# A change to a kernel

A Trainium2 kernel in Tile. Each change is traced through the code before it is run; then its result is given, and at the end why.

## The inputs

From the reference program:

~~~python
D_MODEL = 1024
BATCH = 1
SEQ = 512
DEPTH = 1
HG_HEADS = 4
HG_DK = 128
HG_DV = 128
HG_WIDTH = HG_HEADS * HG_DK
HG_CHUNK = 64
DA_HEADS = 4
DA_HEAD = 64
DA_VDIM = 2 * DA_HEAD
DA_QK_WIDTH = DA_HEADS * 2 * DA_HEAD
DA_WIDTH = DA_HEADS * DA_VDIM
Q_BLOCK = 128
ROPE_THETA = 10000.0
N_GROUPS = 4
EXPERTS_PER_GROUP = 8
N_EXPERTS = N_GROUPS * EXPERTS_PER_GROUP
TOP_K = 2
D_FF_EXPERT = 512
MOE_BLOCK = 128
EPS = 1e-6
IN_COLS = 4 * HG_WIDTH + 2 * DA_QK_WIDTH + DA_WIDTH + 2 * D_MODEL
N_MEM = 256
RMS_EPS = 1e-6
RW_HEADS = 8
RW_HEAD_DIM = 64
RW_WIDTH = RW_HEADS * RW_HEAD_DIM
RW_DECAY_LORA = 64
RW_AAA_LORA = 64
RW_GATE_LORA = 128
RW_GN_EPS = 64e-5
DSA_HEADS = 8
DSA_HEAD_DIM = 64
DSA_WIDTH = DSA_HEADS * DSA_HEAD_DIM
DSA_KV_RANK = 128
IDX_HEADS = 4
IDX_DIM = 64
IDX_TOPK_MAX = 256
X_HEADS = 4
X_HEAD_DIM = 256
X_WIDTH = X_HEADS * X_HEAD_DIM
N_EXPERTS_2 = N_GROUPS * EXPERTS_PER_GROUP
TOP_K_INNER = 2
D_EXPERT = 512
MOE_BLOCK_2 = 256
RW_COLS = sum(RW_SIZES)
def setup_inputs(seed=0):
    out = dict(first_inputs(seed))
    for name, value in second_inputs(seed + 1).items():
        if name != "x":
            out[name + "_2"] = value
    return out
def setup_inputs(seed=0):
    import zlib
    import numpy as np
    out = dict(_drawn_inputs(seed))
    spreads = {}
    factors = {'rw_w2_2': 5.525,
     'rw_a0_2': 3.102,
     'rw_k_k_2': 4.039,
     'rw_k_a_2': 3.235,
     'rw_ln_w_2': 3.67,
     'rw_ln_b_2': 5.35,
     'kv_norm_2': 5.374,
     'b_gate_2': 8.0,
     'norm_cross_2': 6.153,
     'norm_mem_2': 7.185,
     'b_router_g_2': 50.6,
     'b_router_e_2': 31.152,
     'norm_final_2': 7.755,
     'norm_ffn_2': 8.0}
    for name, (base, spread) in spreads.items():
        noise = np.random.default_rng([zlib.crc32(name.encode()), seed]).standard_normal(out[name].shape)
        drawn = base * np.exp(spread * noise) if base else spread * noise
        out[name] = jnp.asarray(drawn.astype(out[name].dtype))
    for name, factor in factors.items():
        out[name] = (out[name] * factor).astype(out[name].dtype)
    return out
~~~

## The kernel

This version passes the check below. Parts that the changes do not touch are left out, as marked.

~~~python
from contextlib import ExitStack
import itertools
import math
import numpy as np
import concourse.bass as bass
import concourse.tile as tile
from concourse import mybir
import concourse._compat as _compat
def _quiet(msg, *args, **kwargs):
    pass
_compat.warn_once_per_call_stack = _quiet
_compat.log.warn_once_per_call_stack = _quiet
# ... lines 13 to 18 left out
BF = mybir.dt.bfloat16
# ... lines 20 to 23 left out
AX = mybir.AxisListType
PSUM = bass.MemoryType.PSUM
T = 512
# ... lines 27 to 52 left out
def halves(w, a, b):
# ... lines 54 to 56 left out
        self.parts, self.at, self.n = [], {}, 0
    def add(self, name, a):
        self.at[name] = (self.n, a.shape[1])
# ... lines 60 to 62 left out
        return np.ascontiguousarray(np.concatenate(self.parts, axis=1), dtype=np.float32)
def prep(inp):
# ... lines 65 to 117 left out
    cs = np.cos(ang).astype(np.float32)
# ... lines 119 to 141 left out
class Net:
    def __init__(self, tc, ins, out, at, dump=None):
        self.tc, self.nc, self.I, self.out, self.at = tc, tc.nc, ins, out, at
        self.dump = dump or {}
        self.es = ExitStack()
        self.pinned, self.late, self.moe_pool = False, None, None
        self.todo, self.ready, self.cur, self.rest, self.bufs = [], [], [], [], {}
# ... lines 149 to 152 left out
    def split(self, hi, lo, src, scale=None, lo_eng=None):
        self.nc.scalar.activation(hi, src, AF.Copy)
        (lo_eng or self.nc.vector).tensor_sub(lo, src, hi.bitcast(F32))
    def mm3(self, out, l, r, start, stop):
        mm = self.mm
        mm(out, l[0], r[0], start=start, stop=False)
        mm(out, l[0], r[1], start=False, stop=False)
        mm(out, l[1], r[0], start=False, stop=stop)
    def pin(self, i):
        if self.pinned:
            self.tc.keep_in_program_order(i)
    def mm(self, *a, **k):
        self.pin(self.nc.tensor.matmul(*a, **k))
# ... lines 166 to 188 left out
    def bank(self, tag, shape=(128, 512), bufs=1, dt=F32):
        if tag == "a":
            self.nbank = (self.nbank + 1) % len(self.bset)
            tag, bufs = self.bset[self.nbank], 1
        return self.ps.tile(list(shape), dt, name="ps_" + tag, tag=tag, bufs=bufs)
    def banks(self, *tags):
        self.bset, self.nbank = tags, -1
# ... lines 196 to 209 left out
    def sqrt_table(self):
        self.tc.keep_in_program_order(self.nc.scalar.activation(self.nq[:, 2, 0:1], self.eps, AF.Sqrt))
# ... lines 212 to 225 left out
    def _norm_tp(self, xs, gain, hi, lo):
        nc = self.nc
        w = len(xs) * 128
        banks = [self.bank(c + str(i)) for c in "da" for i in range(4)]
        for t, x in enumerate(xs):
            for k, b in enumerate(banks):
                nc.tensor.transpose(b[:, t * 128:(t + 1) * 128], x[:, k * 128:(k + 1) * 128], self.c("ident"))
# ... lines 233 to 248 left out
                    self.nc.tensor.transpose(o, x, self.c("ident"))
                else:
                    self.nc.tensor.matmul(o, x, self.c("ident"), start=True, stop=True)
        return b
    def wslot(self, src, pool, tag="wslot", n=None):
        k = src.shape[1] // 512
        t = pool.tile([128, k, 512], F32, name="wslot", tag=tag, bufs=self.bufs.get((pool, tag)))
# ... lines 256 to 274 left out
    def next(self):
        self.ahead(1)
        return self.ready.pop(0)
# ... lines 278 to 283 left out
        for _ in self.dense_steps(*a, **k):
            pass
    def dense_steps(self, nk, act, mode, evac, wk, split_bufs=4, nt=4, pre="d", pool=()):
        nc = self.nc
        banks = [self.bank(pre + str(j)) for j in range(4 if mode == "T" else nt)]
# ... lines 289 to 305 left out
    def dense256(self, nk, act, evac, wk, split_bufs, tags):
        banks = [self.bank(t) for t in tags]
# ... lines 308 to 319 left out
    def dense1(self, rings, late):
        tc, nc, I = self.tc, self.nc, self.I
# ... lines 322 to 324 left out
        B = ex.enter_context(tc.tile_pool(name="d1b", bufs=1, side="right"))
# ... lines 326 to 343 left out
        ident = self.c("ident")
        hT = [A.tile([128, 8, 512], F32R, name="hT%d" % i) for i in range(2)]
# ... lines 346 to 388 left out
        nc.vector.reduce_sum(lm[:, 0:2], lt, axis=AX.X)
# ... lines 390 to 410 left out
        nc.vector.tensor_copy(idb, ident)
        qkT = big("C", (128, 2, 4, 512))
        ss = A.tile([128, 4, 2, 8], F32, name="da_ss")
        for t in range(4):
            sq = k4([128, 1024])
            nc.gpsimd.tensor_mul(sq, raw[:, t, :], raw[:, t, :])
            nc.vector.reduce_sum(ss[:, t], sq.rearrange("p (i h d) -> p i h d", i=2, h=8), axis=AX.X)
        nc.scalar.activation(ss, ss, AF.Sqrt, scale=1.0 / 64, bias=self.eps)
        rr = A.tile([128, 4, 2, 8], F32, name="da_rr")
        nc.vector.reciprocal(rr, ss)
        for t in range(4):
# ... lines 422 to 425 left out
            for i in range(2):
                nc.vector.tensor_mul(a[:, i], nv[:, i], cc[:, t, i][:, None, :].broadcast_to([128, 8, 64]))
                for s in range(2):
                    d0 = slice(s * 32, s * 32 + 32)
                    d1 = slice(32 - s * 32, 64 - s * 32)
# ... lines 431 to 433 left out
            for i in range(2):
                b = self.bank("a")
                for h in range(4):
                    nc.tensor.transpose(b[:, h * 128:(h + 1) * 128],
                                        a[:, i, 2 * h:2 * h + 2, :].rearrange("p h d -> p (h d)"), ident)
                nc.scalar.activation(qkT[:, i, :, t * 128:(t + 1) * 128], b.rearrange("p (h n) -> p h n", h=4), AF.Copy)
        for h in range(4):
            vh = dv[:, :, h * 128:(h + 1) * 128]
            aT = B.tile([128, 4, 512], F32, name="aT", bufs=2)
            for i in range(4):
                n = (i + 1) * 128
                qs = slice(i * 128, n)
                st = wk.tile([128, 8], F32, name="da_st", bufs=4)
                ps = []
                for m in range(2):
                    r = slice(m * 64, (m + 1) * 64)
# ... lines 450 to 452 left out
                    nc.vector.reduce_max(st[:, m:m + 1], b[:, :n], axis=AX.X)
                    nc.vector.tensor_scalar(st[:, 2 + m:3 + m], st[:, m:m + 1], -0.125, None, op0=ALU.mult)
                    pe = k3([128, 512])
                    nc.scalar.activation(pe[:, :n], b[:, :n], AF.Exp, scale=0.125, bias=st[:, 2 + m:3 + m],
                                         accum_out=st[:, 4 + m:5 + m])
                    ps.append(pe)
# ... lines 459 to 462 left out
                b = self.bank("a2")
                for j in range(i + 1):
                    nc.tensor.transpose(b[:, j * 128:(j + 1) * 128], ps[0][:, j * 128:(j + 1) * 128], ident)
                nc.scalar.activation(aT[:, :i + 1, qs], b[:, :n].rearrange("p (j q) -> p j q", q=128), AF.Copy)
            b = self.bank("a2")
# ... lines 468 to 470 left out
        self.banks("a0", "a1", "a2")
# ... lines 472 to 479 left out
        nc.scalar.activation(r, b, AF.Sqrt, scale=1.0 / 128, bias=self.eps)
# ... lines 481 to 488 left out
        dense(8, hT, "T", lambda j, b: nc.scalar.activation(th[:, j, :], b, AF.Tanh, scale=0.5))
        hq = big("E")
        dense(8, hT, "T", lambda j, b: nc.scalar.activation(hq[:, j, :], b, AF.Copy))
        hv = big("F")
        dense(8, hT, "N", lambda j, b: nc.scalar.activation(hv[:, j, :], b, AF.Copy))
        self.banks("a3")
# ... lines 495 to 510 left out
        for h in range(4):
# ... lines 512 to 520 left out
            nc.scalar.activation(dr, dr, AF.Exp, scale=-1.0)
            nc.gpsimd.tensor_mul(krel[:, h, :], kk[:, h, :], dr)
            nc.scalar.activation(de, de, AF.Exp, scale=-1.0)
# ... lines 524 to 529 left out
        S = B.tile([128, 4, 128], F32, name="hgS", bufs=2)
        nc.vector.memset(S, 0.0)
        for m in range(4):
            tok = slice(m * 128, (m + 1) * 128)
            b = self.bank("a", (128, 4, 64))
            for h in range(4):
                for p in range(2):
                    c = slice(m * 128 + p * 64, m * 128 + p * 64 + 64)
# ... lines 538 to 541 left out
            for h in range(4):
                nc.tensor.transpose(b[:, h, :], kend[:, h, tok], ident)
            ke = k2([128, 4, 128])
            nc.scalar.activation(ke, b, AF.Copy)
            for p in range(2):
                r = slice(p * 64, (p + 1) * 64)
                c = slice(m * 128 + p * 64, m * 128 + p * 64 + 64)
                So = S
                if 2 * m + p < 7:
# ... lines 551 to 553 left out
                    S = B.tile([128, 4, 128], F32, name="hgS", bufs=2)
                    for h in range(4):
                        nc.vector.scalar_tensor_tensor(S[:, h, :], So[:, h, :], eend[:, h, 2 * m + p:2 * m + p + 1],
# ... lines 557 to 564 left out
        def out_norm(o, gcol, out):
# ... lines 566 to 571 left out
            nc.scalar.activation(r, b, AF.Sqrt, scale=1.0 / 128, bias=self.eps)
            nc.vector.reciprocal(r, r)
            for h in range(4):
                b = self.tok_spread(r, 2 * h, 1)
                nc.vector.scalar_tensor_tensor(out(h), o(h), gcol, b, op0=ALU.mult, op1=ALU.mult)
        out_norm(lambda h: oT[:, h, :], gh[:, 0:1], lambda h: oT[:, h, :])
        gt = {}
        def gate(i):
            gt[i] = big("gt%d" % i)
            dense(8, hT, "T", lambda j, b: nc.scalar.activation(gt[i][:, j, :], b, AF.Tanh, scale=0.5))
# ... lines 582 to 584 left out
        def ev_og(j, b):
            s = k2([128, 512])
            nc.scalar.activation(s, b, AF.Tanh, scale=0.5)
# ... lines 588 to 590 left out
        dense(8, hT, "T", ev_og)
        mx = [A.tile([128, 8, 512], F32R, name="hT%d" % i, tag="hT%d" % i) for i in range(2)]
# ... lines 593 to 598 left out
        for i in range(2):
            def ev_hg(j, b, i=i):
# ... lines 601 to 604 left out
                nc.scalar.activation(mx[0][:, c, :], t, AF.Copy, scale=0.5)
# ... lines 606 to 621 left out
    def route_load(self, pool, wr_d, br_d, gain_d):
# ... lines 623 to 627 left out
        self.gain = pool.tile([128, 8], F32, name="gain")
        self.rs = pool.tile([128, 4, 5], F32, name="rs")
        nc.scalar.dma_start(self.gain, gain_d)
# ... lines 631 to 633 left out
        self.oneb = pool.tile([128, 128], BF, name="oneb")
        nc.vector.memset(self.oneb, 1.0)
        nc.vector.tensor_tensor(self.wr, self.wr, self.gain[:, :, None].broadcast_to([128, 8, 36]), op=ALU.mult)
    def warm(self, tag, n, x):
        b = self.bank(tag, (128, 64))
        for _ in range(n):
            self.mm(b, self.oneb, x[:, 0:64], start=True, stop=True)
    def route_half(self, i, tmp):
        nc = self.nc
        if i == 0:
            self.lps = self.bank("a3", (128, 4, 36))
            self.banks("a0", "a1", "a2")
        if i:
            xl = self.late.tile([128, 4, 512], F32, name="xl", tag="xg")
        for t in range(4):
            b = self.bank("a")
            for k in range(4):
                c = i * 512 + k * 128
                nc.tensor.transpose(b[:, k * 128:(k + 1) * 128], self.acc[:, t, c:c + 128], self.c("ident"))
# ... lines 653 to 657 left out
            for k in range(4):
                nc.tensor.matmul(self.lps[:, t, :], x[:, k * 128:(k + 1) * 128], self.wr[:, 4 * i + k, :],
                                 start=(i == 0 and t == 0 and k == 0), stop=(i == 1 and t == 3 and k == 3),
                                 skip_group_check=True)
# ... lines 662 to 664 left out
        if i:
            for t in range(4):
                nc.scalar.activation(rs[:, t, 3:4], rs[:, t, 1:2], AF.Sqrt, scale=1.0 / D, bias=rs[:, t, 2:3])
            nc.vector.reciprocal(rs[:, :, 4], rs[:, :, 3])
            self.warm("d1", 150, self.oneb)
# ... lines 670 to 672 left out
    def moe(self, W, ring, memory=False, after=None):
        tc, nc = self.tc, self.nc
        es = ExitStack()
        L = es.enter_context(tc.tile_pool(name="moe", bufs=1))
        self.moe_pool = es.enter_context(tc.tile_pool(name="ringm", bufs=NM))
        acc, cm, br, rs, lps, gain = self.acc, self.cm, self.br, self.rs, self.lps, self.gain
        cget = lambda nm: self.col(cm, "constsm", nm)
        ident, iota, pidx = self.c("ident"), cget("iota"), cget("pidx")
        tri = L.tile([128, 128], BF, name="tri")
        nc.vector.tensor_copy(tri, cget("tri"))
        oneb = self.oneb
        onec = L.tile([128, 2], F32, name="onec")
        nc.vector.memset(onec, 1.0)
        xgs = lambda: self.late.tile([128, 8, 256], F32, name="xg", tag="xg")
        yys = lambda: self.late.tile([128, 2, D], F32R, name="yy", tag="yy", bufs=1)
        xs = [L.tile([128, 4, D], F32R, name="xs%d" % i) for i in range(2)]
        for t in range(4):
            r = rs[:, t, 4:5]
            if t < 2:
                nc.scalar.activation(xs[0][:, t, :], acc[:, t, :], AF.Copy, scale=r)
                nc.vector.scalar_tensor_tensor(xs[1][:, t, :], acc[:, t, :], r, xs[0][:, t, :].bitcast(F32),
                                               op0=ALU.mult, op1=ALU.subtract)
            else:
                x = L.tile([128, D], F32, name="xn", tag="krow")
                nc.scalar.activation(x, acc[:, t, :], AF.Copy, scale=r)
# ... lines 698 to 724 left out
        M = L.tile([128, 4, 2, 32], F32, name="M", tag="s1")
# ... lines 726 to 729 left out
        rps = self.bank("d2", (128, 5, 32))
        for t in range(4):
            for u in range(t):
                nc.tensor.matmul(rps[:, t, :], oneb, C[:, u, :], start=(u == 0), stop=False)
            nc.tensor.matmul(rps[:, t, :], tri, C[:, t, :], start=(t == 0), stop=True)
        for u in range(4):
            nc.tensor.matmul(rps[:, 4, :], oneb, C[:, u, :], start=(u == 0), stop=(u == 3))
        self.warm("d1", 80, C.rearrange("p t e -> p (t e)"))
# ... lines 738 to 740 left out
        nc.vector.reduce_sum(rk[:, 0], mt, axis=AX.X)
# ... lines 742 to 745 left out
        nc.vector.reduce_sum(rk[:, 1].rearrange("p t j -> p (t j)"), q7, axis=AX.X)
        key = L.tile([128, 4, 2], F32, name="key")
        nc.vector.scalar_tensor_tensor(key, mf[:, :, 0:2], 64.0, rk[:, 0], op0=ALU.mult, op1=ALU.add)
        nc.vector.scalar_tensor_tensor(key, rk[:, 1], 1984.0, key, op0=ALU.mult, op1=ALU.add)
# ... lines 750 to 752 left out
        gm = L.tile([128, 4, 32, 2], F32R, name="gm")
        def weights():
            g2 = L.tile([128, 4, 4], F32, name="ge2")
            nc.vector.tensor_tensor(g2, lg[:, :, 0:4], mv[:, 0, :, 0:1].broadcast_to([128, 4, 4]), op=ALU.subtract)
            nc.scalar.activation(g2, g2, AF.Exp)
            gw = L.tile([128, 8, 4], F32, name="gw")
            nc.vector.reduce_sum(gw[:, 0, :], g2, axis=AX.X)
            nc.vector.reciprocal(gw[:, 1, :], gw[:, 0, :])
            nc.vector.tensor_sub(gw[:, 2, :], mv[:, 1, :, 1], mv[:, 1, :, 0])
            nc.scalar.activation(gw[:, 3, :], gw[:, 2, :], AF.Exp)
            nc.vector.tensor_scalar(gw[:, 4, :], gw[:, 3, :], 1.0, None, op0=ALU.add)
            nc.vector.reciprocal(gw[:, 5, :], gw[:, 4, :])
            nc.vector.tensor_mul(G[:, :, 0], gw[:, 1, :], gw[:, 5, :])
            nc.vector.tensor_mul(G[:, :, 1], G[:, :, 0], gw[:, 3, :])
            nc.vector.tensor_tensor(mt, M, G[:, :, :, None].broadcast_to([128, 4, 2, 32]), op=ALU.mult)
            nc.vector.tensor_add(M[:, :, 0, :], mt[:, :, 0, :], mt[:, :, 1, :])
# ... lines 769 to 841 stand in the diff
        def extra():
            sid = L.tile([128, 1], F32, name="x_sid")
            nc.vector.memset(sid, -1.0)
            n = nc.values_load(exi[0:1, 16:17], min_val=0, max_val=15)
            with tc.For_i(0, n):
                e = nc.values_load(exi[0:1, 0:1], min_val=0, max_val=31)
                io = L.tile([128, 128], F32, name="x_io", tag="s1")
                nc.vector.memset(io, -1.0)
                nc.vector.tensor_scalar(io[:, 0:64], iota[:, 0:64], xt[:, 1, 0:1], None, op0=ALU.add)
                nc.vector.tensor_add(sid[0:64], pidx[0:64], xt[0:64, 1, 0:1])
                oh = L.tile([128, 4, 256], F32R, name="oh")
                og = L.tile([128, 2, 128], F32, name="x_og", tag="hidT")
                bg = self.bank("d2", (128, 2))
                for t in range(4):
                    nc.vector.tensor_scalar(oh[:, t, 0:128], io, key[:, t, 0:1], None, op0=ALU.is_equal)
                    nc.vector.scalar_tensor_tensor(oh[:, t, 0:128], io, key[:, t, 1:2], oh[:, t, 0:128].bitcast(F32),
                                                   op0=ALU.is_equal, op1=ALU.add)
                    for j in range(2):
                        nc.vector.tensor_scalar(og[:, j, :], io, key[:, t, j:j + 1], G[:, t, j:j + 1],
                                                op0=ALU.is_equal, op1=ALU.mult)
                    nc.vector.tensor_add(og[:, 0, :], og[:, 0, :], og[:, 1, :])
                    nc.tensor.matmul(bg, og[:, 0, :], onec, start=(t == 0), stop=(t == 3))
                gc = L.tile([128, 1], F32, name="gc", bufs=4)
                nc.vector.tensor_copy(gc, bg[:, 0:1])
                xg = xgs()
                gather(oh, 128, xg)
                ws = {}
                def w(i):
# ... lines 870 to 876 stand in the diff
                nc.vector.tensor_copy(xt[:, 3, 0:15], xt[:, 0, 1:16])
                nc.vector.tensor_copy(xt[:, 0, 0:15], xt[:, 3, 0:15])
                nc.vector.tensor_copy(exi[:, 0:15], xt[:, 3, 0:15])
        def keys_values():
            m32 = xgs()
            nc.scalar.dma_start(m32, self.memd)
            ms = [yys().rearrange("p i (k n) -> p (i k n)", k=4),
                  self.late.tile([128, 4, 512], F32R, name="ms", tag="wslot", bufs=3)
                  .rearrange("p k n -> p (k n)")]
            mm = [m.rearrange("p (i k n) -> p i k n", i=2, k=4) for m in ms]
            mh, ml = [m[:, 0] for m in mm], [m[:, 1] for m in mm]
            for g in range(2):
                for q in range(2):
                    c = slice(2 * q, 2 * q + 2)
                    self.split(mh[g][:, c, :], ml[g][:, c, :], m32[:, 4 * g + 2 * q:4 * g + 2 * q + 2, :])
            self.kvd = self.dram.tile([2, 2, 128, 4, 256], F32, name="kvd")
            wo = L.tile([128, 4, 256], F32R, name="oh")
            for v in range(2):
                for i in range(2):
                    banks = [self.bank("a") for _ in range(2)]
                    for k in range(8):
# ... lines 898 to 900 left out
                        else:
                            wh = L.tile([128, 512], F32R, name="S")
                            wl = L.tile([128, 512], F32R, name="s1")
                        with tc.high_priority():
                            self.split(wh, wl, raw)
                        ah, al = mh[k // 4][:, k % 4, :], ml[k // 4][:, k % 4, :]
                        for j in range(2 if v else 4):
                            c = slice(j * 128, (j + 1) * 128)
                            if v:
                                out, l, r = banks[j], (ah[:, c], al[:, c]), (wh, wl)
# ... lines 911 to 919 stand in the diff
                    nc.scalar.dma_start(self.kvd[v, i], o)
        krow = L.tile([128, 2, 512], F32, name="krow", tag="krow")
        gcs = []
        def blocks():
            ex = L.tile([128, 4, 32], F32, name="ex")
            e7 = L.tile([128, 32, 16], F32, name="e7", tag="oh")
            nc.vector.tensor_tensor(e7[:, :, 0:7], cnt[:, :, None].broadcast_to([128, 32, 7]),
                                    m64[:, None, :].broadcast_to([128, 32, 7]), op=ALU.is_gt)
            nc.vector.reduce_sum(ex[:, 0, :], e7[:, :, 0:7], axis=AX.X)
# ... lines 929 to 935 left out
            nc.vector.reduce_sum(xt[:, 0, :], e8, axis=AX.X)
            nc.vector.tensor_tensor(e8, e8, ex[:, 0, None, :].broadcast_to([128, 16, 32]), op=ALU.mult)
            nc.vector.reduce_sum(xt[:, 1, :], e8, axis=AX.X)
# ... lines 939 to 944 left out
            nc.vector.tensor_copy(exi[:, 16:17], ex[:, 2, 31:32])
            return xt, exi
        def onehot(p):
            kq = L.tile([128, 4, 2], F32, name="kq", bufs=2)
            nc.vector.tensor_scalar(kq, key, -128.0 * p, None, op0=ALU.add)
            oh = L.tile([128, 4, 256], F32R, name="oh")
            for t in range(4):
                nc.vector.tensor_scalar(oh[:, t, :], iota[:, 0:256], kq[:, t, 0:1], None, op0=ALU.is_equal)
# ... lines 953 to 988 stand in the diff
                    while (i, e) not in ws:
                        n = len(ws)
# ... lines 991 to 1022 stand in the diff
    def pairs(self, W):
        a = [W[2 * p + e, i] for p in range(16) for i in range(6) for e in range(2)]
        return a[:-2] + [(x, 256) for x in a[-2:]]
    def dense2(self):
        tc, nc, I = self.tc, self.nc, self.I
        es = ExitStack()
        A = es.enter_context(tc.tile_pool(name="d2a", bufs=1))
        wk = es.enter_context(tc.tile_pool(name="d2w", bufs=1))
        self.plan(halves(I["wd2"], 0, 27), [], [(es.enter_context(tc.tile_pool(name="ring2", bufs=2)), "wslot")])
        k2 = lambda shape, dt=F32: wk.tile(shape, dt, name="k2", bufs=4)
        k3 = lambda shape, dt=F32: wk.tile(shape, dt, name="k3", bufs=3)
        big = lambda tag, shape=(128, 4, 512), dt=F32: A.tile(list(shape), dt, name=tag, tag=tag)
        dense = lambda nk, act, mode, evac, pre="d", pool=(): self.dense(nk, act, mode, evac, wk, split_bufs=3, pre=pre, pool=pool)
        ident = self.c("ident")
# ... lines 1037 to 1044 left out
        hT = [big("hT%d" % i, (128, 8, 512), F32R) for i in range(2)]
        xn = big("X2", (128, 4, D))
        self._norm4([xn[:, t, :] for t in range(4)])
        self._norm_tp([xn[:, t, :] for t in range(4)], col("norm_mix_2"), hT[0], hT[1])
# ... lines 1049 to 1064 left out
        def shifted(dst, b, j):
            nc.scalar.activation(dst, b, AF.Copy, scale=omu[:, j:j + 1])
# ... lines 1067 to 1073 left out
        xg = A.tile([128, 512], F32, name="xg")
        def ev_misc(j, b):
            if j < 2:
                shifted((xw, xg)[j], b, 12 + j)
            else:
                nc.scalar.activation(qix[:, j - 2, :], b, AF.Copy)
        dense(8, hT, "T", ev_misc)
        rr, kr, vr = big("r"), big("k"), big("v")
        dense(8, hT, "T", lambda j, b: shifted(kr[:, j, :], b, 4 + j))
# ... lines 1083 to 1088 left out
        hs = A.tile([128, 4, 8], F32, name="hs")
        pair = bd64[:, 0:128:64]
        bn = self.bank("a", (128, 4, 8))
        for p in range(4):
            sq = k2([128, 512])
            nc.scalar.activation(sq, kr[:, p, :], AF.Square, scale=col("rw_k_k_2")[:, p:p + 1])
            self.tok_sums(bn, sq, 2 * p, pair)
        nc.scalar.activation(hs, bn, AF.Sqrt)
        nc.vector.tensor_scalar(hs, hs, 1e-12, 2.0, op0=ALU.max, op1=ALU.mult)
        nc.vector.reciprocal(hs, hs)
        nc.scalar.activation(xw[0:64], xw[0:64], AF.Tanh)
        nc.scalar.activation(xg, xg, AF.Tanh, scale=0.5)
# ... lines 1101 to 1104 left out
        for p in range(4):
            pc = slice(p * 128, (p + 1) * 128)
# ... lines 1107 to 1109 left out
            nc.scalar.activation(ld, b, AF.Tanh, scale=0.5, bias=hw0[:, p:p + 1])
# ... lines 1111 to 1113 left out
            nc.scalar.activation(th, b, AF.Tanh, scale=0.5, bias=ha0[:, p:p + 1])
# ... lines 1115 to 1120 left out
            nc.scalar.activation(cum, cum, AF.Exp, scale=-1.0)
            b = self.tok_spread(hs, 2 * p, 2)
# ... lines 1123 to 1135 left out
        def gram(m, x):
            bs = [self.bank("a", (128, 2, 4, 64)) for _ in range(2)]
            for u in range(2):
                c = 2 * m + u
                for q in range(4):
                    for hp in range(2):
                        r = slice(hp * 64, hp * 64 + 64)
# ... lines 1143 to 1145 left out
            y = slice(x * 64, x * 64 + 64)
# ... lines 1147 to 1158 left out
        Lsy, Xs = big("S", (128, 32, 32)), big("qT", (128, 2, 32, 32))
# ... lines 1160 to 1173 left out
        dense(8, hT, "T", lambda j, b: shifted(rr[:, j, :], b, j), pool=range(0, 8))
        dense(8, hT, "T", lambda j, b: shifted(vr[:, j, :], b, 8 + j), pool=range(0, 8))
        nc.vector.tensor_scalar(xg, xg, 0.5, 0.5, op0=ALU.mult, op1=ALU.add)
        for p in range(4):
            pc = slice(p * 128, (p + 1) * 128)
# ... lines 1179 to 1183 left out
            for m in range(4):
                nc.tensor.transpose(b[:, m, :], vr[:, p, m * 128:(m + 1) * 128], ident)
            for u in range(2):
                r = slice(u * 64, u * 64 + 64)
# ... lines 1188 to 1194 left out
        for p in range(4):
            for j in range(2):
# ... lines 1197 to 1200 left out
                for i in range(4):
                    nc.tensor.transpose(b[:, i, :], sp[:, i, :], ident)
# ... lines 1203 to 1205 left out
        def ev_ck(j, b):
# ... lines 1207 to 1211 left out
            nc.scalar.activation(wT, b[64:68], AF.Copy, scale=1.0 / 16)
        self.dense256(8, hT, ev_ck, wk, 3, ("d0", "d1"))
        b = self.bank("a")
        for t in range(4):
            nc.tensor.transpose(b[:, t * 128:(t + 1) * 128], lT[:, t * 128:(t + 1) * 128], ident)
        nc.scalar.activation(ckw.rearrange("p t n -> p (t n)"), b, AF.Copy)
        b = self.bank("a", (128, 4, 4))
        for t in range(4):
            nc.tensor.transpose(b[:, t, :], wT[:, t * 128:(t + 1) * 128], ident[64:68, 64:68])
# ... lines 1221 to 1224 left out
        nc.vector.tensor_copy(idb, ident)
# ... lines 1226 to 1230 left out
        def scores():
            for i in range(1, 4):
                n = (i + 1) * 128
                sc = scs[i]
                for h in range(4):
                    r = slice((h % 2) * 64, (h % 2) * 64 + 64)
                    b = self.bank("a")
                    self.mm(b[:, :n], qix[r, h // 2, i * 128:n], kix[r, :n], start=True, stop=True)
# ... lines 1239 to 1245 left out
                    if h % 2:
                        yield
        def select():
            for i in range(1, 4):
# ... lines 1250 to 1253 left out
                for _ in range(16):
                    self.pin(nc.vector.max(m8, sc[:, :n]))
                    self.pin(nc.vector.match_replace(sc[:, :n], m8, sc[:, :n], -3.0e38))
                    yield
# ... lines 1258 to 1272 left out
        query = self.dense_steps(8, hT, "T", lambda j, b: nc.scalar.activation(qT[:, j, :], b, AF.Copy), wk, split_bufs=3,
                                 pool=range(8))
        def some(it, n):
            for _ in range(n):
                next(it, None)
        def cross1(m, u):
            w = (1 - u) * 64
            lo, up = slice(w, w + 32), slice(w + 32, w + 64)
            b = self.bank("a", (128, 8, 32))
            for h in range(8):
                self.mm(b[up, h, :], GG[m // 2][lo, m % 2 * 2 + u, h, 32:64], Zt[lo, m, h, 0:32], start=True, stop=True,
                        tile_position=(w, w + 32))
            vt = k2([128, 8, 32])
            nc.scalar.activation(vt[up], b[up], AF.Copy)
            return vt
        def cross2(m, u, vt):
            w = (1 - u) * 64
            lo, up = slice(w, w + 32), slice(w + 32, w + 64)
            b = self.bank("a", (128, 8, 32))
            for h in range(8):
                self.mm(b[lo, h, :], vt[up, h, :], Z[up, m, h, 32:64], start=True, stop=True, tile_position=(w + 32, w))
            nc.vector.tensor_copy(Z[lo, m, :, 32:64], b[lo])
        some(query, 0)
        self.pinned = True
        for _ in scores():
# ... lines 1298 to 1306 left out
        self.pinned = False
        for _ in query:
            pass
        cs = A.tile([128, 2, 4], F32, name="cs")
        sq = k3([128, 512])
        for t in range(4):
            nc.scalar.activation(sq[:, 0:128], ckw[:, t, :], AF.Square, accum_out=cs[:, 0, t:t + 1])
        nc.scalar.activation(cs[:, 0, :], cs[:, 0, :], AF.Sqrt, scale=1.0 / 128, bias=self.eps)
        nc.vector.reciprocal(cs[:, 1, :], cs[:, 0, :])
        for t in range(4):
            nc.vector.scalar_tensor_tensor(cN[:, t, :], ckw[:, t, :], cs[:, 1, t:t + 1], kvn, op0=ALU.mult, op1=ALU.mult)
        b = self.bank("a")
        for t in range(4):
            nc.tensor.transpose(b[:, t * 128:(t + 1) * 128], cN[:, t, :], ident)
        nc.scalar.activation(cT, b, AF.Copy)
        gt = [big("pT"), Zt.rearrange("p m h n -> p (m h n)").rearrange("p (j t) -> p j t", j=4)]
        def ev_g(i, j, b):
            nc.scalar.activation(gt[i][:, j, :], b, AF.Tanh, scale=0.5, bias=hbg[:, 4 * i + j:4 * i + j + 1])
        def others():
            for i in range(2):
                yield from self.dense_steps(8, hT, "T", lambda j, b: ev_g(i, j, b), wk, split_bufs=3)
        others, select = others(), select()
        S = big("S", (128, 2, 4, 128))
        nc.gpsimd.memset(S, 0.0)
        self.pinned = True
        for c in range(8):
            m, u = divmod(c, 2)
            rv, r = slice(u * 64, u * 64 + 64), slice(64 - u * 64, 128 - u * 64)
            Gc, Xc = GG[c // 4][:, c % 4], BKt[c // 4][:, c % 4]
            So, Sn = S[:, c % 2], S[:, 1 - c % 2]
            b = self.bank("a", (128, 8, 64))
            for h in range(8):
                self.mm(b[r, h, :], Gc[rv, h, 0:64], VU[rv, c, h * 64:(h + 1) * 64], start=(h == 0), stop=False,
                                 skip_group_check=True)
            if c:
                for q in range(4):
                    self.mm(b[r, 2 * q:2 * q + 2, :].rearrange("p h n -> p (h n)"), AR[:, q, c, 0, :], So[:, q, :],
                                     start=False, stop=False, skip_group_check=True)
# ... lines 1345 to 1348 left out
            for h in range(8):
                self.mm(b[r, h, :], Z[r, m, h, :], R[r, h, :], start=True, stop=True)
# ... lines 1351 to 1353 left out
            if c < 7:
                if c:
                    for e in range(2):
                        x = slice(e * 64, e * 64 + 64)
                        nc.gpsimd.tensor_tensor(Sn[x, :, x], So[x, :, x], Pc[x, :, c:c + 1].broadcast_to([64, 4, 64]),
                                                op=ALU.mult)
                for h in range(8):
                    o = bs[(h % 2) * 64:(h % 2) * 64 + 64, h // 2, :]
                    self.mm(o, Xc[:, h * 64:(h + 1) * 64], VU[:, c, h * 64:(h + 1) * 64], start=True, stop=True)
                for e in range(2):
                    x = slice(e * 64, e * 64 + 64)
                    if c:
                        self.pin(nc.vector.tensor_add(Sn[x, :, x], Sn[x, :, x], bs[x]))
# ... lines 1367 to 1369 left out
            for h in range(8):
                o = yp[(h % 2) * 64:(h % 2) * 64 + 64, h // 2, :]
                self.mm(o, VU[:, c, h * 64:(h + 1) * 64], Gc[:, h, 64:128], start=(h < 2), stop=False,
                                 skip_group_check=True)
            if c:
                for q in range(4):
                    self.mm(yp[:, q, :], So[:, q, :], AR[:, q, c, 1, :], start=False, stop=False,
                                     skip_group_check=True)
# ... lines 1378 to 1380 left out
        self.pinned = False
        for _ in select:
            pass
# ... lines 1384 to 1390 left out
        gs = A.tile([128, 4, 8], F32, name="gs", tag="hs")
# ... lines 1392 to 1400 left out
        nc.scalar.activation(gs, bn, AF.Sqrt, scale=1.0 / 64, bias=e64)
        nc.vector.reciprocal(gs, gs)
        for p in range(4):
# ... lines 1404 to 1409 left out
            nc.tensor.matmul(b, g2w[:, p * 128:(p + 1) * 128], xg, start=True, stop=True)
# ... lines 1411 to 1413 left out
        for _ in others:
# ... lines 1415 to 1493 left out
    def cross(self, rings, late):
        tc, nc, I = self.tc, self.nc, self.I
# ... lines 1496 to 1499 left out
        B = ex.enter_context(tc.tile_pool(name="xb", bufs=1, side="right"))
        k2 = lambda shape: A.tile(shape, F32, name="k2", bufs=4)
        ident = self.c("ident")
# ... lines 1503 to 1506 left out
        hT = [A.tile([128, 8, 512], F32R, name="hT0"), B.tile([128, 8, 512], F32R, name="hT1")]
# ... lines 1508 to 1512 left out
        for i in range(2):
# ... lines 1514 to 1522 left out
            oT.append(A.tile([128, 2, 4, 512], F32R, name="oT%d" % i, tag="hT0" if i else "oT"))
# ... lines 1524 to 1567 left out
        tc, nc, I = self.tc, self.nc, self.I
# ... lines 1569 to 1579 left out
def net(tc, I, out, at, dump=None):
    N = Net(tc, I, out, at, dump)
    N.persistent()
    def rings(es, n, table, name, first, mid=[]):
        pre = es.enter_context(tc.tile_pool(name="route", bufs=1, side="right"))
# ... lines 1585 to 1590 left out
        z, yy, xg, m = ("late", "wslot"), ("late", "yy"), ("late", "xg"), ("moe", "wslot")
# ... lines 1592 to 1600 left out
    def late(es):
        N.late = es.enter_context(tc.tile_pool(name="late", bufs=2, side="right"))
        N.bufs = {(N.late, "wslot"): 3, (N.late, "yy"): 1}
# ... lines 1604 to 1627 left out
    at = A.pop("_at")
    nc = _bacc.Bacc("TRN2", target_bir_lowering=False, num_devices=1)
    I = {}
# ... lines 1631 to 1634 left out
        I[name] = nc.dram_tensor("in_%s_dram" % name, a.shape, mybir.dt.from_np(a.dtype), kind="ExternalInput").ap()
# ... lines 1636 to 1640 left out
~~~

## The check

Each version is built for the chip and then run in the instruction-level simulator with its race detector on. The run must end, and the outputs must be finite and agree with the reference within bounds. A version can fail by a data race, a semaphore race, a deadlock, NaN or inf, wrong values, a read of memory that it has not written, or a refusal by the build. The simulator fills memory that was never written with NaN and refuses most reads of bytes that still belong to an earlier tile. Tile gives a tile its slot at its first write; tiles of one tag take their slots in the order in which the code first writes them, while other ready work may be reordered; a deadlock over slots is found when the kernel is built.

## Change 1, to the kernel above

~~~diff
--- before.py
+++ after.py
@@ -769,73 +769,68 @@
             self.split(gm[:, :, :, 0], gm[:, :, :, 1], M[:, :, 0, :])
         def gather(oh, n, xg, ks=range(8)):
             for k in ks:
-                b = self.bank(("d3", "a3")[k % 2])
+                b = self.bank("a")
                 for t in range(4):
                     for i in range(2):
                         self.mm(b[:, :n], xs[i][:, t, k * 128:(k + 1) * 128], oh[:, t, :n],
                                 start=(t == 0 and i == 0), stop=(t == 3 and i == 1))
-                if k % 2 == 0:
-                    nc.scalar.activation(xg[:, k, :n], b[:, :n], AF.Copy, scale=gain[:, k:k + 1])
-                else:
-                    nc.vector.tensor_scalar(xg[:, k, :n], b[:, :n], gain[:, k:k + 1], None, op0=ALU.mult)
+                nc.scalar.activation(xg[:, k, :n], b[:, :n], AF.Copy, scale=gain[:, k:k + 1])
         def scat(sid):
             S = L.tile([128, 512], F32R, name="S")
             nc.vector.tensor_scalar(S, krow[:, 0, :], sid, None, op0=ALU.is_equal)
             nc.vector.scalar_tensor_tensor(S, krow[:, 1, :], sid, S.bitcast(F32), op0=ALU.is_equal, op1=ALU.add)
             return S
-        def ffn(xg, c0, halves, rest, first=None, fill=lambda i: None, done=lambda t, c: None, last=False):
-            m = 128 // len(halves)
+        def up(xg, c0, ws, last=False):
+            m = 128 // len(ws)
             hb = []
             for j in range(2):
                 b = self.bank("d%d" % j)
                 for k in range(8):
-                    if first and j == 0:
-                        self.pinned = True
-                        first(k)
-                    if j and k >= 1:
-                        self.pinned = False
                     if last and k % 4 == 0 and (j or k):
-                        self.pinned = True
-                        self.warm("d3", 50, self.oneb)
-                        self.pinned = False
-                    for e, w in enumerate(halves):
+                        self.warm("d2", 50, self.oneb)
+                    for e, w in enumerate(ws):
                         r = slice(e * m, e * m + m)
                         self.mm(b[r, :], xg[:, k, c0 + e * m:c0 + e * m + m], w(2 * j + k // 4)[:, k % 4, :],
                                 start=(k == 0), stop=(k == 7))
                 hb.append(b)
-            gcol, S = rest()
-            fill(0)
             s1 = L.tile([128, 512], F32, name="s1")
             nc.scalar.activation(s1, hb[0], AF.Silu)
             nc.vector.tensor_mul(s1, hb[1], s1)
+            return s1
+        def turned(s1):
             b = self.bank("d2", (128, 4, 128))
             for f in range(4):
-                nc.tensor.transpose(b[:, f, :], s1[:, f * 128:(f + 1) * 128], ident)
+                self.pin(nc.tensor.transpose(b[:, f, :], s1[:, f * 128:(f + 1) * 128], ident))
             hT = L.tile([128, 4, 128], F32, name="hidT")
             nc.scalar.activation(hT, b, AF.Copy)
-            fill(1)
+            return hT
+        def runs(last):
+            x = (0, 512, 768, 1024) if last else (0, 512, 1024)
+            return [slice(*x) for x in zip(x, x[1:])]
+        def down(hT, ws, gcol, last=False):
+            m = 128 // len(ws)
             yy = yys()
             y = [yy[:, i, :] for i in range(2)]
-            runs = (0, 512, 768, 1024) if last else (0, 512, 1024)
-            cs = [slice(*x) for x in zip(runs, runs[1:])]
-            for n, c in enumerate(cs):
+            for c in runs(last):
                 b = self.bank("a")[:, :c.stop - c.start]
                 for f in range(4):
-                    for e, w in enumerate(halves):
+                    for e, w in enumerate(ws):
                         r = slice(e * m, e * m + m)
-                        nc.tensor.matmul(b[r, :], hT[:, f, r], w(4 + c.start // 512)[:, f, c.start % 512:c.start % 512 + b.shape[1]],
-                                         start=(f == 0), stop=(f == 3))
+                        self.mm(b[r, :], hT[:, f, r], w(4 + c.start // 512)[:, f, c.start % 512:c.start % 512 + b.shape[1]],
+                                start=(f == 0), stop=(f == 3))
                 nc.scalar.activation(y[0][:, c], b, AF.Copy, scale=gcol)
                 nc.vector.scalar_tensor_tensor(y[1][:, c], b, gcol, y[0][:, c].bitcast(F32),
                                                op0=ALU.mult, op1=ALU.subtract)
-            fill(2)
-            for n, c in enumerate(cs):
+            return y
+        def scatter(S, y, done=lambda t, c: None, last=False):
+            for c in runs(last):
                 for t in range(4):
                     b = self.bank("a")[:, :c.stop - c.start]
                     for i in range(2):
-                        nc.tensor.matmul(b, S[:, t * 128:(t + 1) * 128], y[i][:, c], start=(i == 0), stop=(i == 1))
+                        self.mm(b, S[:, t * 128:(t + 1) * 128], y[i][:, c], start=(i == 0), stop=(i == 1))
                     nc.vector.tensor_add(acc[:, t, c], acc[:, t, c], b)
                     done(t, c)
+                    yield
         def square(t, c):
             if c.stop % 512 == 0:
                 self.half_square(t, c.stop // 512 - 1, L.tile([128, 512], F32, name="sq", tag="s1"), t == 3 and c.stop == D)
@@ -870,7 +865,9 @@
                     if i not in ws:
                         ws[i] = self.wslot(W[e, i], ring)
                     return ws[i]
-                ffn(xg, 0, [w], lambda: (gc, scat(sid)), done=square)
+                y = down(turned(up(xg, 0, [w])), [w], gc)
+                for _ in scatter(scat(sid), y, square):
+                    pass
                 self.row_scale()
                 nc.vector.tensor_copy(xt[:, 2, 0:15], xt[:, 1, 1:16])
                 nc.vector.tensor_copy(xt[:, 1, 0:15], xt[:, 2, 0:15])
@@ -911,9 +908,9 @@
                             else:
                                 out, l, r = banks[j // 2][:, (j % 2) * 256:(j % 2) * 256 + 256], (wh[:, c], wl[:, c]), (ah, al)
                             first = k == 0 and (v == 1 or j % 2 == 0)
-                            nc.tensor.matmul(out, l[0], r[0], start=first, stop=False, skip_group_check=True)
-                            nc.tensor.matmul(out, l[0], r[1], start=False, stop=False, skip_group_check=True)
-                            nc.tensor.matmul(out, l[1], r[0], start=False, stop=k == 7, skip_group_check=True)
+                            self.mm(out, l[0], r[0], start=first, stop=False, skip_group_check=True)
+                            self.mm(out, l[0], r[1], start=False, stop=False, skip_group_check=True)
+                            self.mm(out, l[1], r[0], start=False, stop=k == 7, skip_group_check=True)
                     o = m32[:, 4 * i:4 * i + 4, :]
                     for j in range(2):
                         nc.scalar.activation(o[:, 2 * j:2 * j + 2, :].rearrange("p k n -> p (k n)"), banks[j], AF.Copy)
@@ -953,36 +950,24 @@
                 nc.vector.scalar_tensor_tensor(oh[:, t, :], iota[:, 0:256], kq[:, t, 1:2], oh[:, t, :].bitcast(F32),
                                                op0=ALU.is_equal, op1=ALU.add)
             return oh
-        def gates(oh, p):
+        def gates(oh):
+            b = self.bank("a", (128, 2, 2, 2))
             for q in range(2):
-                b = self.bank("d2", (128, 2, 2))
                 for t in range(4):
-                    e = 2 * (p + q)
-                    nc.tensor.matmul(b.rearrange("p e i -> p (e i)"), oh[:, t, q * 128:q * 128 + 128],
-                                     gm[:, t, e:e + 2, :].rearrange("p e i -> p (e i)"), start=(t == 0), stop=(t == 3))
-                gc = L.tile([128, 1], F32, name="gc", bufs=4)
-                for e in range(2):
-                    r = slice(e * 64, e * 64 + 64)
-                    nc.vector.reduce_sum(gc[r], b[r, e, :], axis=AX.X)
-                gcs.append(gc)
-        self.banks("a0", "a1", "a2")
-        oh, xg, xg2 = onehot(0), xgs(), None
+                    e = 2 * (len(gcs) + q)
+                    self.mm(b[:, q].rearrange("p e i -> p (e i)"), oh[:, t, q * 128:q * 128 + 128],
+                            gm[:, t, e:e + 2, :].rearrange("p e i -> p (e i)"), start=(t == 0), stop=(t == 3))
+            gc = L.tile([128, 2], F32, name="gc", bufs=4)
+            for e in range(2):
+                r = slice(e * 64, e * 64 + 64)
+                nc.vector.reduce_sum(gc[r], b[r, :, e, :], axis=AX.X)
+            gcs.extend([gc[:, 0:1], gc[:, 1:2]])
+        self.banks("a0", "a1", "a2", "a3", "d3")
+        oh, xgb, steps = onehot(0), [xgs()], iter(())
+        gather(oh, 256, xgb[0])
+        self.pinned = True
         for p in range(16):
-            def rest():
-                nonlocal oh
-                if p == 0:
-                    weights()
-                    for j in range(2):
-                        b = self.bank("a")
-                        for t in range(4):
-                            nc.tensor.transpose(b[:, t * 128:(t + 1) * 128], key[:, t, j:j + 1].to_broadcast([128, 128]), ident)
-                        nc.scalar.activation(krow[:, j, :], b, AF.Copy)
-                    gates(oh, 0)
-                    oh = onehot(2)
-                    gates(oh, 2)
-                sid = L.tile([128, 1], F32, name="sid", bufs=2)
-                nc.vector.tensor_scalar(sid, pidx, 128.0 * p, None, op0=ALU.add)
-                return gcs.pop(0), scat(sid)
+            q, last = p // 2, p == 15
             ws = {}
             def half(e):
                 def w(i):
@@ -991,32 +976,54 @@
                         ws[n // 2, n % 2] = self.next()
                     return ws[i, e]
                 return w
-            def fill(i):
-                nonlocal xg2
-                if p == 15 and i == 1:
-                    self.sqrt_table()
-                if 0 < p < 14:
-                    xg2 = xg2 or xgs()
-                    for _ in range(((2, 2, 4) if p == 1 else (2, 1, 1))[i]):
-                        gather(oh, 256, xg2, (units.pop(0),))
-            if p % 2 == 0:
-                xg, xg2, units = xg2 or xg, None, list(range(8))
-            if p == 14:
-                self.banks("a0", "a1", "a2", "a3")
+            hs = [half(0), half(1)]
+            s1 = up(xgb[q], (p % 2) * 128, hs, last)
+            units = []
+            if p == 0:
+                weights()
+                for j in range(2):
+                    b = self.bank("a")
+                    for t in range(4):
+                        self.pin(nc.tensor.transpose(b[:, t * 128:(t + 1) * 128],
+                                                     key[:, t, j:j + 1].to_broadcast([128, 128]), ident))
+                    nc.scalar.activation(krow[:, j, :], b, AF.Copy)
+                gates(oh)
+                oh = onehot(2)
+            elif p < 14:
+                if p % 2 == 0 or p == 1:
+                    gates(oh)
+                    xgb.append(xgs())
+                units = range(8) if p == 1 else range(4 * (p % 2), 4 * (p % 2) + 4)
+            gather(oh, 256, xgb[-1], units)
+            if not units:
+                for _ in range(4):
+                    next(steps, None)
+            hT = turned(s1)
+            for _ in steps:
+                pass
+            if p % 2 and p < 13:
+                oh = onehot(p + 3)
+            sid = L.tile([128, 1], F32, name="sid", bufs=2)
+            nc.vector.tensor_scalar(sid, pidx, 128.0 * p, None, op0=ALU.add)
+            S = scat(sid)
+            if last:
+                self.sqrt_table()
+            y = down(hT, hs, gcs[p], last)
             def done(t, c):
-                if p == 15:
+                if last:
                     if t == c.start == 0 and after:
                         after(xgs())
                     square(t, c)
-            first = None if p else lambda k: gather(oh, 256, xg, range(k + 1 if k else 0, min(k + 2, 8)))
-            ffn(xg, (p % 2) * 128, [half(0), half(1)], rest, first, fill, done, p == 15)
+            steps = scatter(S, y, done, last)
             if p == 1:
                 xt, exi = blocks()
             if p == KVP - 1 and memory:
+                for _ in steps:
+                    pass
                 keys_values()
-            if p % 2 and p < 13:
-                oh = onehot(p + 3)
-                gates(oh, p + 3)
+        for _ in steps:
+            pass
+        self.pinned = False
         self.row_scale()
         extra()
         es.close()
~~~

### Trace

1. The hunks in order.
- `gather`: banks change from d3/a3 to the rotating "a", and evacuation is all on ScalarE.
- `ffn` is split into `up` (d0, d1, tag s1; warm on d2), `turned` (d2, hidT), `down` (yy, "a") and `scatter`, now a generator.
- `extra`: calls the pieces and drains the generator.
- `keys_values`: matmuls go through `self.mm`, so they can be pinned.
- `gates`: one "a" tile (128,2,2,2), with `gc` now [128,2].
- Main loop: `self.pinned = True` throughout, five rotating banks, and scatter of p deferred into p+1. `onehot(p + 3)` moves ahead of `down`, `blocks()` and `keys_values()`.

2. Do the xg indices match the one-hots?
- At p=0, `gather(oh, 256, xgb[0])` uses onehot(0), then `oh = onehot(2)`.
- At p=1, xgb[1] is filled with all eight k, then onehot(4). At p=2 and p=3, xgb[2] is filled from onehot(4) with k 0..3 and 4..7.
- At p=12 xgb[7] is appended, filled at 12 and 13 from onehot(14), and read by `up` at 14 and 15.
- `late` has bufs=2: xgb[2] needs xgb[0]'s slot, last read by `up` at p=1.
The indices and slots agree.

3. Does `gates` pick the right columns and survive sharing a bank?
- `e = 2 * (len(gcs) + q)` gives 0 and 2 at p=0, 4 and 6 at p=1, 8 and 10 at p=2. Eight calls give 16 entries, read as `gcs[p]`.
- q=1's first matmul has start set and clears the bank's written bits. The Trainium skill's PSUM page says bits are cleared, not data; q=0's group is already finished, and q=1 writes other columns.
- `b[r, :, e, :]` reduces to [64,2], the shape of `gc[r]`. `gm` is written in `weights()` before the first call.
This closes.

4. PSUM: a0..a3 and d0..d3 make eight banks. `a3` held `lps`, and the old p=0 gather already wrote a3 before `weights()`. Warm on d2 at p=15 takes the bank after `turned(14)` has been evacuated and before `turned(15)` needs it. No bank is lost.

5. Do S and yy with one slot each hold the deferred scatter? At trip p, `for _ in steps: pass` runs before `S = scat(sid)` and before `down` allocates `yy`. All readers of the old S and yy are therefore issued first in the pinned order. At `KVP - 1` the steps are drained before `yys()` in `keys_values`. These two close.

6. `done` closes over `last`, a variable of `moe`. Trip 14's generator is drained inside trip 15, where `last` is True. Thus trip 14's `done` also runs `after(xgs())` and `square(t, c)`.
- The first four of these run between `s1 = up(...)` and `turned(s1)`, and `square` takes a tile of tag "s1" (one slot). That tile waits for the transposes in `turned`. The transposes do not wait for it, so unpinned square work can follow them.
- The early sums are computed again at trip 15. `extra` also repeats `square` with the same arguments, so repetition is an established use.
- `after` runs twice; its body is left out. The third xg tile in `extra` needs the first one released.
No printed line makes this fail.

7. Tag "oh" in L (bufs=1) has these users: `onehot`, `e7` in `blocks()` (tag="oh"), `wo` in `keys_values` (name "oh", hence tag "oh"), and `extra`. Formerly `blocks()` and `keys_values()` came before `oh = onehot(p + 3)`, in the gap where the old one-hot had no reader left. Now the one-hot is first written before both.

8. Trip p=1 by hand.
- `oh = onehot(4)` takes the single slot. Its readers are `gates` at p=2 and `gather` at p=2 and p=3.
- `blocks()` then writes `e7`, which needs the slot and must wait for the p=3 gather matmuls.
- Must anything before the p=3 gather wait for e7? `exi` and `xt` are read in `extra`. e7's VectorE work is not pinned and can be passed over.
- e8's allocation, between the printed lines of `blocks()`, is left out. If it is a view of e7, nothing else is caught. If it has tag "s1", p=2's `s1` would queue behind it and a cycle would form.
From the printed lines this place is a long delay, not a proven cycle.

9. Trip p = KVP-1 with memory set.
- KVP's value is left out. For odd p, the place where m32's xg slot is free, take p=7.
- `oh = onehot(10)` holds the slot until the gathers of p=8 and p=9. Then `wo = L.tile([128, 4, 256], F32R, name="oh")` asks for the same slot.
- wo's use is in the left-out branch beside `wh = L.tile(..., name="S")`, so it plausibly holds split weights for alternate k. The keys' products now go through `self.mm` with `self.pinned` True, so they stand in program order before p=8's gathers.
- If those products read wo, the chain is: products wait for wo; wo waits for release of onehot(10); release waits for gathers at p=8 and p=9; the pinned gathers wait for the products. That is a cycle the build would find.
- With KVP-1 = 13 no `onehot` follows, the slot is free and the cycle is absent.

10. Which is likelier? The old order put both users of tag "oh" immediately ahead of the conditional `onehot`, an arrangement needed at p=1 and at any odd KVP-1 below 13. The change reverses it at every such p while also pinning the matmuls that used to be free to move. Any odd value from 1 to 11 closes the cycle.

11. Weighing: indices, banks, gates, S and yy close on printed lines. The doubled `done` is wasteful and seems harmless. The moved `onehot` is the serious fault: it puts a live one-hot ahead of e7 and wo in a one-slot tag, and the pinned key/value products complete a cycle for most values of KVP. The forecast is a slot deadlock found at build, with uncertainty because KVP and wo's use are left out.

Verdict before the run: it deadlocks (chance of passing: 40 in 100).

### Result

The version deadlocked.

~~~text
DeadlockException: Deadlock detected!
Tile wslot_6014 (needed by I-6015, InstDMACopy from kernel.py::257) is waiting for a slot of tag 'wslot' (without tag= or offset=, a tile's tag is its name) of pool 'ringm' (bufs=2); all of that tag's slots are held by wslot_5605, wslot_5667.
Tile wslot_5935 (needed by I-5936, InstDMACopy from kernel.py::257) is waiting for a slot of tag 'wslot' (without tag= or offset=, a tile's tag is its name) of pool 'ringy' (bufs=7); all of that tag's slots are held by wslot_5538, wslot_5734, wslot_5772, wslot_5815, wslot_5853, wslot_5895, wslot_5898.
Tile oh_5473 (needed by I-5494, InstActivation from kernel.py::154) is waiting for a slot of tag 'oh' (without tag= or offset=, a tile's tag is its name) of pool 'moe' (bufs=1); all of that tag's slots are held by oh_5383.
Tile sid_6367 (needed by I-6368, InstTensorScalarPtr from kernel.py::1007) is waiting for a slot of tag 'sid' (without tag= or offset=, a tile's tag is its name) of pool 'moe' (bufs=2); all of that tag's slots are held by sid_6007, sid_6186.
Tile wslot_5932 (needed by I-5933, InstDMACopy from kernel.py::257) is waiting for a slot of tag 'wslot' (without tag= or offset=, a tile's tag is its name) of pool 'ringx' (bufs=2); all of that tag's slots are held by wslot_5476, wslot_5923.
Tile wslot_5920 (needed by I-5921, InstDMACopy from kernel.py::257) is waiting for a slot of tag 'wslot' (without tag= or offset=, a tile's tag is its name) of pool 'late' (bufs=3); all of that tag's slots are held by ms_5463, wslot_5907, wslot_5910.
Tile S_5540 (needed by I-5542, InstActivation from kernel.py::154) is waiting for a slot of tag 'S' (without tag= or offset=, a tile's tag is its name) of pool 'moe' (bufs=1); all of that tag's slots are held by S_5508.
If the tiles on a line above must be live at the same time, raise bufs= for their tag or give some of them another tag.
  line 1644, in kernel: with tile.TileContext(nc, schedule_with_timeline_sim=True) as tc:
~~~

## Trying a fix

Step 9 found it: `oh_5473`, written by `split` (line 154), is `wo`; `oh_5383` is the moved one-hot holding the only slot. `onehot(p + 3)` must follow both other users of its tag. Step 6's late-read `last` is also bound, so trip 14 skips `after`.

~~~diff
--- before.py
+++ after.py
@@ -1002,6 +1002,4 @@
             for _ in steps:
                 pass
-            if p % 2 and p < 13:
-                oh = onehot(p + 3)
             sid = L.tile([128, 1], F32, name="sid", bufs=2)
             nc.vector.tensor_scalar(sid, pidx, 128.0 * p, None, op0=ALU.add)
@@ -1010,5 +1008,5 @@
                 self.sqrt_table()
             y = down(hT, hs, gcs[p], last)
-            def done(t, c):
+            def done(t, c, last=last):
                 if last:
                     if t == c.start == 0 and after:
@@ -1022,4 +1020,6 @@
                     pass
                 keys_values()
+            if p % 2 and p < 13:
+                oh = onehot(p + 3)
         for _ in steps:
             pass
~~~

At an odd trip the old one-hot's last gather now precedes `e7` and `wo`, and the new one-hot waits only for them, so the pinned products no longer wait for later gathers. No tile is added. Binding `last` restores a single `after` call and leaves squares to trip 15. The remaining risk is a second cycle hidden by the first, likely among the left-out weight slots, or wrong values in the split pieces. Chance of passing: 82 in 100.

The patched version passed the check.

The pass confirms that the slot cycle is gone; the patched version was not run on a chip. It cures the fault, giving up only the one-hot's place ahead of `down`. Nothing shows that the `last=last` hunk was needed. "must follow both other users" is too strong: `extra` also uses the tag, and step 8 shows only a delay at `e7`.

## Why change 1 failed

The deciding rule is the check's: tiles of one tag take their slots at first write, in code order. A slot is then freed only after the last use of the tile that holds it, so the pinned program order must let that tile's readers run before work that waits for the slot. Before the change, `keys_values()` stood ahead of `oh = onehot(p + 3)`, where the earlier one-hot had no reader left, and its products were not pinned.

On a chip. The build stops while the instructions are being ordered, so no program exists and nothing reaches a chip.

The trace in hindsight. The true cause was reached. Steps 7 and 9 decided it: the single 'oh' slot, the moved one-hot and the pinned products. Step 9's "plausibly holds split weights" rested on a left-out branch and its p=7 was an example; I-5494 from `split`, waiting for tag 'oh', supports the first.

Step 10's "an arrangement needed at p=1" lacks support: step 8 showed only a delay there, and no tile of `blocks()` is among the waiters.

KVP's value stays unprinted.

To carry over. When a tile's first write is moved ahead of a call, list every tile of its tag inside that call and count the slots. Then check whether program-order pinning, or any other wait, puts the call's work ahead of the readers that would free the slot.
